# A change to a kernel

A Trainium2 kernel in raw Bass. Each change is traced through the code before it is run; then its result is given, and at the end why.

## The inputs

From the reference program:

~~~python
D_MODEL = 1024
BATCH = 1
SEQ = 1024
DEPTH = 1
HEAD_DIM = 64
FOX_HEADS = 8
FOX_WIDTH = FOX_HEADS * HEAD_DIM
MLSTM_HEADS = 8
MLSTM_QK_DIM = 32
MLSTM_V_DIM = 64
MLSTM_QK_WIDTH = MLSTM_HEADS * MLSTM_QK_DIM
MLSTM_V_WIDTH = MLSTM_HEADS * MLSTM_V_DIM
MIX_WIDTH = FOX_WIDTH + MLSTM_V_WIDTH
CONV_WIDTH = 4
FOX_BLOCK = 128
MLSTM_CHUNK = 64
SPLIT_WIDTHS = (FOX_WIDTH, FOX_WIDTH, FOX_WIDTH, FOX_HEADS,
                MLSTM_QK_WIDTH, MLSTM_QK_WIDTH, MLSTM_V_WIDTH,
                MLSTM_HEADS, MLSTM_HEADS, MLSTM_V_WIDTH)
IN_PROJ_WIDTH = sum(SPLIT_WIDTHS)
N_EXPERTS = 32
TOP_K = 4
D_EXPERT = D_MODEL
SWIGLU_ALPHA = 1.702
SWIGLU_LIMIT = 7.0
MOE_BLOCK = 128
NORM_EPS = 1e-5
kernel_name = "hymba_fox_mlstm_moe_layer"
_drawn_inputs = setup_inputs
def setup_inputs(seed: int = 0) -> dict:
    key = jax.random.key(seed)
    ks = jax.random.split(key, 20)
    n = jax.random.normal
    L = DEPTH
    return {
        "x": n(ks[0], (BATCH, SEQ, D_MODEL), jnp.float32),
        "attn_norm_w": 1.0 + 0.02 * n(ks[1], (L, D_MODEL), jnp.float32),
        "w_in": n(ks[2], (L, D_MODEL, IN_PROJ_WIDTH), jnp.float32) * D_MODEL ** -0.5,
        "fox_f_bias": 3.0 + 0.5 * n(ks[3], (L, FOX_HEADS), jnp.float32),
        "fox_q_norm_w": 1.0 + 0.02 * n(ks[4], (L, HEAD_DIM), jnp.float32),
        "fox_k_norm_w": 1.0 + 0.02 * n(ks[5], (L, HEAD_DIM), jnp.float32),
        "fox_out_norm_w": 1.0 + 0.02 * n(ks[6], (L, FOX_WIDTH), jnp.float32),
        "mlstm_conv_w": 0.5 * n(ks[7], (L, CONV_WIDTH, 2 * MLSTM_QK_WIDTH), jnp.float32),
        "mlstm_i_bias": 0.1 * n(ks[8], (L, MLSTM_HEADS), jnp.float32),
        "mlstm_f_bias": 3.0 + 0.5 * n(ks[9], (L, MLSTM_HEADS), jnp.float32),
        "mlstm_out_norm_w": 1.0 + 0.02 * n(ks[10], (L, MLSTM_V_WIDTH), jnp.float32),
        "w_out": n(ks[11], (L, MIX_WIDTH, D_MODEL), jnp.float32) * MIX_WIDTH ** -0.5,
        "moe_norm_w": 1.0 + 0.02 * n(ks[12], (L, D_MODEL), jnp.float32),
        "router_w": n(ks[13], (L, D_MODEL, N_EXPERTS), jnp.float32) * D_MODEL ** -0.5,
        "router_b": 0.01 * n(ks[14], (L, N_EXPERTS), jnp.float32),
        "expert_w_gate_up": n(ks[15], (L, N_EXPERTS, D_MODEL, 2 * D_EXPERT), jnp.float32) * D_MODEL ** -0.5,
        "expert_b_gate_up": 0.01 * n(ks[16], (L, N_EXPERTS, 2 * D_EXPERT), jnp.float32),
        "expert_w_down": n(ks[17], (L, N_EXPERTS, D_EXPERT, D_MODEL), jnp.float32) * D_EXPERT ** -0.5,
        "expert_b_down": 0.01 * n(ks[18], (L, N_EXPERTS, D_MODEL), jnp.float32),
    }
def setup_inputs(seed=0):
    import zlib
    import numpy as np
    out = dict(_drawn_inputs(seed))
    spreads = {}
    factors = {'mlstm_i_bias': 8.0, 'expert_b_gate_up': 8.0, 'expert_b_down': 8.0}
    for name, (base, spread) in spreads.items():
        noise = np.random.default_rng([zlib.crc32(name.encode()), seed]).standard_normal(out[name].shape)
        drawn = base * np.exp(spread * noise) if base else spread * noise
        out[name] = __import__('jax').numpy.asarray(drawn.astype(out[name].dtype))
    for name, factor in factors.items():
        out[name] = (out[name] * factor).astype(out[name].dtype)
    return out
~~~

## The kernel

This version passes the check below. Parts that the changes do not touch are left out, as marked.

~~~python
import math
import concourse.bass as bass
from concourse import mybir
P = 128
D = 1024
S = 1024
TT = S // P
KT = D // P
H = 8
HD = 64
QK = 32
AUG = HD + 2
SC = 2 * HD
VA = HD + 1
NE = 32
TOPK = 4
CH = 512
# ... lines 18 to 27 left out
GU = 4
HC = CH // 2
C_FQ, C_FK, C_FV, C_FF, C_MQ, C_MV, C_MI, C_MF, C_MO = 0, 512, 1024, 1536, 1544, 2056, 2568, 2576, 2584
def layer_kernel(nc, A, out):
    f32, f32r, i32, u32 = mybir.dt.float32, mybir.dt.float32r, mybir.dt.int32, mybir.dt.uint32
    ALU, ACT, AX = mybir.AluOpType, mybir.ActivationFunctionType, mybir.AxisListType
    X = AX.X
# ... lines 35 to 66 left out
    ident = ext.take("ident", [P, P])
    A_CONST = ext.at
    ones = ext.take("ones", [P, P])
    before = ext.take("before", [P, P])
# ... lines 71 to 85 left out
    MY = Region(A_RAW, 16 * KB).take("MY", [P, TT, CH])
# ... lines 87 to 108 left out
    KA = r3x.take("KA", [P, H, S], f32r)
    KB_ = r3x.take("KB", [P, H, S], f32r)
    CROW, MROW, STK = HD, HD + 2, HD + 2 + 2 * H
# ... lines 112 to 137 left out
    bank_pairs = [nc.alloc_psum_tensor(f"banks{2 * i}_{2 * i + 1}", [P, 2 * CH], f32) for i in range(4)]
    ps = [bank_pairs[i // 2][:, (i % 2) * CH:(i % 2 + 1) * CH] for i in range(8)]
    def pair(i, n):
        return bank_pairs[i][:, 0:n]
# ... lines 142 to 144 left out
    dV, dMV, dMO = dram("dV", [S, CH]), dram("dMV", [S, CH]), dram("dMO", [S, CH])
# ... lines 146 to 157 left out
    def sem(name):
        held.append(nc.alloc_semaphore(name))
# ... lines 160 to 165 left out
    def tok(t):
        return slice(t * P, (t + 1) * P)
    def bc(ap, shape):
        return ap.broadcast_to(shape)
# ... lines 170 to 175 left out
        def link(ins):
            n[0] += 1
            ins.then_inc(s, 1)
            eng.wait_ge(s, n[0])
# ... lines 180 to 221 left out
        FREED.append((READER[kind], len([x for x in OUTS[:i + 1] if READER[x[0]] == READER[kind]])))
# ... lines 223 to 230 left out
    def stage12():
# ... lines 232 to 264 left out
        with nc.Block() as block:
            @block.sync
            def _(sp):
# ... lines 268 to 280 left out
                def values(t):
# ... lines 282 to 286 left out
                    sp.dma_start(VAU[:, t % 2, :, 0:HD], dMV[tok(t), :].rearrange("p (h d) -> p h d", h=H)).then_inc(s_v[t % 2], 16)
# ... lines 288 to 325 left out
                def raw_rows(j):
# ... lines 327 to 336 left out
                    if 3 <= j < EARLY + 3:
                        t = j - 3
                        sp.wait_ge(s_free["act"], FREED[OUT_OF["kt", (t, 1)]][1])
                        sp.dma_start(KA[0:HD, :, tok(t)].bitcast(f32), KB_[0:HD, :, tok(t)].bitcast(f32)).then_inc(s_kaug, 16)
                    if j == 4:
                        sp.wait_ge(s_out, OUT_OF["v", 3] + 1)
                        sp.dma_start(KA[CROW:CROW + 2, :, 0:CH].bitcast(f32), dC[:, :, 0:CH]).then_inc(s_kaug, 16)
# ... lines 344 to 386 left out
            def _(pool):
# ... lines 388 to 411 left out
                pool.memset(VAU[:, :, :, HD:VA], 1.0).then_inc(s_init, 1)
# ... lines 413 to 416 left out
                pool.tensor_scalar(qkw[:, 0, :], qkw[:, 0, :], HD ** -0.5, None, ALU.mult).then_inc(s_c, 1)
# ... lines 418 to 422 left out
                def root(x):
# ... lines 424 to 427 left out
                    inv_root(pool, link, rsq[:, i % 2], ssq[:, i % 2], HD).then_inc(s_rsq, 1)
# ... lines 429 to 433 left out
                def weigh_keys(t):
# ... lines 435 to 439 left out
                    pool.tensor_tensor(kw[:].rearrange("p (h d) -> p h d", h=H), KTOK[:, t % 2].rearrange("p (h d) -> p h d", h=H),
                                       bc(ex[:, 1, t].unsqueeze(2), [P, H, QK]), ALU.mult).then_inc(s_kw, 1)
                def exponents(t):
                    pool.wait_ge(s_mx[t % 2], 16 * (t // 2 + 1))
                    pool.tensor_tensor(MBC[:, t % 2], bc(causalT[:].unsqueeze(1), [P, H, P]), MBC[:, t % 2], ALU.subtract).then_inc(s_Dm, 1)
# ... lines 445 to 478 left out
            def _(act):
                link = chain(act, "s1_act")
                def split_hi(n, q):
# ... lines 482 to 487 left out
                    act.activation(WH1[:, 2 * q:2 * q + 2], RW[:, 2 * q:2 * q + 2], ACT.Copy).then_inc(s_whi, 1)
# ... lines 489 to 504 left out
                def spread(t):
# ... lines 506 to 509 left out
                    for h in range(H):
                        rows = slice(32 * (h % 4), 32 * (h % 4) + 32)
                        last = act.activation(QZ[rows, h], QKT[rows, h // 4, tok(t)], ACT.Copy)
                    last.then_inc(s_qz, 1)
                def piece(t, s):
# ... lines 515 to 520 left out
                    if s == 1 and t < TT:
# ... lines 522 to 524 left out
                        act.activation(KTOK[:, t % 2].rearrange("p (g c) -> p g c", g=2), pair(1, 2 * CH).rearrange("p (g c) -> p g c", g=2)[:, :, CH - P:CH], ACT.Copy).then_inc(s_ktok, 1)
# ... lines 526 to 548 left out
                act.activation(GH[:], graw[:], ACT.Copy).then_inc(s_ghi, 1)
# ... lines 550 to 558 left out
                for j in range(TT):
# ... lines 560 to 566 left out
                    act.activation(U[:, j // 2, 3 + (j % 2) * CH:3 + (j % 2 + 1) * CH], ps[4 + o % RING][:], ACT.Copy).then_inc(s_free["act"], 1)
# ... lines 568 to 570 left out
                act.activation(cneg[0:H], R[0:H], ACT.Copy, scale=-1.0).then_inc(s_cn, 1)
                for b in range(2):
                    act.wait_ge(s_tr, b + 1)
                    act.activation(TR[:, 4 * b:4 * b + 4, :].rearrange("p t c -> p (t c)"), ps[b][:], ACT.Copy).then_inc(s_e, 1)
                sigmoid(2)
                sigmoid(3)
                def rounded(x):
# ... lines 578 to 584 left out
                    act.activation(parts[:, :, 0 if x[0] == "k" else 1], stage[:, STAGE_OF[x] % SR], ACT.Copy).then_inc(s_hq, 1)
                def keys_out(t):
                    for g in range(2):
                        o = OUT_OF["kt", (t, g)]
                        act.wait_ge(s_out, o + 1)
                        act.activation(KB_[:, 4 * g:4 * g + 4, tok(t)], ps[4 + o % RING][:].rearrange("p (h c) -> p h c", h=4), ACT.Copy).then_inc(s_free["act"], 1)
# ... lines 591 to 615 left out
            def _(dve):
# ... lines 617 to 652 left out
                def squares(t):
                    dve.wait_ge(s_ysq, t + 1)
                    dve.tensor_reduce(ysum[:, t % 2], ysq.rearrange("p (h c) -> p h c", h=H), X, ALU.add).then_inc(s_ysum, 1)
# ... lines 656 to 663 left out
                def state(t):
                    dve.wait_ge(s_upd, t + 1)
                    for h in range(H):
                        j, g = h % 4, h // 4
                        rows, cols = slice(32 * j, 32 * j + 32), slice(j * VA, (j + 1) * VA)
# ... lines 669 to 671 left out
                def quotient(t):
# ... lines 673 to 679 left out
                    dve.tensor_tensor(MY[:, t].rearrange("p (h d) -> p h d", h=H), num[:, :, 0:HD], bc(d.unsqueeze(2), [P, H, HD]), ALU.mult).then_inc(s_y, 1)
# ... lines 681 to 695 left out
                def sums(x):
# ... lines 697 to 700 left out
                    dve.tensor_reduce(ssq[:, i % 2], sq[:].rearrange("p (h c) -> p h c", h=H), X, ALU.add).then_inc(s_ssq, 1)
                def normed(x):
# ... lines 703 to 705 left out
                    dve.tensor_tensor(stage[:, STAGE_OF[x] % SR], ps[4 + o % RING][:].rearrange("p (h c) -> p h c", h=H),
                                      bc(rsq[:, i % 2].unsqueeze(2), [P, H, HD]), ALU.mult).then_inc(s_free["dve"], 1)
# ... lines 708 to 781 left out
            def _(pe):
# ... lines 783 to 836 left out
                def update(t):
                    pe.wait_ge(s_kw, t + 1)
                    pe.wait_ge(s_num, t + 1)
                    for g in range(2):
                        last = pe.matmul(ps[2 + g][:, 0:4 * VA], kw[:, g * P:(g + 1) * P], VAU[:, t % 2, 4 * g:4 * g + 4].rearrange("p h c -> p (h c)"), start=True, stop=True)
                    last.then_inc(s_upd, 1)
# ... lines 843 to 872 left out
                for g in range(2):
# ... lines 874 to 876 left out
                    cols = slice(g * CH, (g + 1) * CH)
# ... lines 878 to 882 left out
                def turn_keys(t):
                    pe.wait_ge(s_kraw[t % 2], 16 * (t // 2 + 1))
                    for g in range(2):
# ... lines 886 to 888 left out
                        for i in range(4):
                            last = pe.transpose(ps[4 + o % RING][:, i * P:(i + 1) * P], KRAW[t % 2][:, 4 * g + i].rearrange("p a d -> p (a d)"), ident[:])
                        last.then_inc(s_out, 1)
                def inside(u, hf):
                    piece(*slot(2 * u + hf))
                    if hf == 1 and early_keys(u) is not None:
# ... lines 895 to 901 left out
    QA = r3x.take("QA", [P, 2, H, CH], f32r)
    QB = r3x.take("QB", [P, 2, H, CH], f32r)
    MIX = Region(A_RAW + 16 * KB, 16 * KB).take("MIX", [P, TT, CH])
    r3r = Region(A_RAW + 32 * KB, 16 * KB)
    qks = [r3r.take("qks0", [P, 2, H, 2, HD]), Region(A_RAW + 24 * KB, 8 * KB).take("qks1", [P, 2, H, 2, HD])]
    OE = r3r.take("OE", [P, 2, CH])
    r3t = Region(A_TR, 4 * KB)
    fw = r3t.take("fw", [P, CH])
    sq4 = r3t.take("sq4", [P, 2, 4, HD])
    r3e = Region(E0, left - (E0 - A_E))
    VT = r3e.take("VT", [P, TT, H, VA])
# ... lines 913 to 916 left out
    causTR = r3e.take("causTR", [P, P], f32r)
    mcol = r3e.take("mcol", [P, 2, STK], f32r)
# ... lines 919 to 933 stand in the diff
    LASTS = {UNIT_OF[s, h, 4 * s + 3]: s * H + h for s in range(2) for h in range(H)}
    NHEAD = 2 * H
    def split_after(u):
        q, r = divmod(u - UNIT_OF[1, 5, 2], 6)
# ... lines 938 to 959 stand in the diff
        if rows_after(u_) is not None:
            TURNS.append(("rows", rows_after(u_)))
        if turned_after(u_) is not None:
            TURNS.append(("out", turned_after(u_)))
# ... lines 964 to 969 stand in the diff
            for q in range(4):
                sp.dma_start(WRAW[c][:, 2 * q:2 * q + 2], w_out[:, 2 * q:2 * q + 2, c * CH:(c + 1) * CH]).then_inc(s_wr[c][q], 16)
    def vin(t):
        return qks[t % 4 // 2][:, 0, 4 * (t % 2):4 * (t % 2) + 4].rearrange("p h a d -> p (h a d)")
# ... lines 974 to 980 left out
    WRAW.append(r4x.take("WRAW1", [P, KT, CH]))
# ... lines 982 to 1079 left out
    def load_half(sp, c, e, hf):
        for g in range(2):
            ks = slice(hf * HK + 2 * g, hf * HK + 2 * g + 2)
            if c < GU:
                at = (c % 2) * D + (c // 2) * CH
                src = w_gu[bass.ds(e, 1), :, ks, at:at + CH]
            else:
                src = w_dn[bass.ds(e, 1), :, ks, (c - GU) * CH:(c - GU + 1) * CH]
            sp.dma_start(RAW[:, c % 3, ks], src.rearrange("a p k n -> p (a k) n")).then_inc(s_raw[c % 3][hf], 16)
# ... lines 1089 to 1093 left out
    def bias_rows(rows, j):
        return rows[:, j * CH:(j + 1) * CH]
    def split_hi(act, i, hf):
        ks = slice(hf * HK, (hf + 1) * HK)
        act.activation(VH[:, i, ks], RAW[:, i, ks], ACT.Copy).then_inc(s_hi, 1)
    def split_lo(dve, i, hf, rounded):
        dve.wait_ge(s_hi, rounded)
        ks = slice(hf * HK, (hf + 1) * HK)
# ... lines 1102 to 1109 left out
    HI, LO = (slice(0, P), slice(P, NW)), (slice(NW + UN, 2 * NW), slice(NW, NW + UN))
    token_bank = (pair(3, KT * P), ps[4])
    s_blocks, s_turns = nc.alloc_semaphore("s6_blocks"), nc.alloc_semaphore("s6_turns")
    s_xT, s_xhi, s_x = (nc.alloc_semaphore("s6_" + n) for n in ("xT", "xhi", "x"))
    def tokens(pe, h):
        for k in range(KT if h == 0 else HK):
            last = pe.transpose(token_bank[h][:, k * P:(k + 1) * P], xg[:, h, k * P:(k + 1) * P], ident[:])
# ... lines 1117 to 1124 left out
    def tokens_hi(act, h, count):
        act.wait_ge(s_xT, count)
        act.activation(token_part(HI, h), turned_rows(h), ACT.Copy).then_inc(s_xhi, 1)
# ... lines 1128 to 1130 left out
    def stage3():
        def s3(n):
            return sem("s3_" + n)
        s_ld, s_vl = [[s3(f"ld{i}{b}") for b in range(2)] for i in range(2)], [s3(f"vl{b}") for b in range(4)]
        s_one = s3("one")
        s_fw, s_aug, s_const, s_hots, s_vt = (s3(n) for n in ("outw", "aug", "const", "hots", "vt"))
# ... lines 1137 to 1143 stand in the diff
        held.extend([*s_wr[0], *s_wr[1]])
        s_wb, s_rw, s_xr, s_st = s4("wb"), s4("rw"), [s4("x0"), s4("x1")], [s4("st0"), s4("st1")]
        s_sh = [s4("sh0"), s4("sh1")]
# ... lines 1147 to 1158 left out
        def on_sync(sp):
            def tile(t):
                for i, src in ((1, dQ), (0, dK)):
                    if i == 0 and t < EARLY:
                        continue
                    if i == 0 and t == EARLY:
                        sp.wait_ge(s_vt, TT)
# ... lines 1166 to 1181 stand in the diff
            sp.wait_ge(s_S, UNIT_OF[1, H // 2, 0])
            load_out_weights(sp)
            sp.wait_ge(s_vt, TT)
            sp.wait_ge(s_T, TURN_OF["prep", TT - 1, 3] + 1)
# ... lines 1186 to 1188 left out
            sp.wait_ge(s_T, TURN_OF["out", NHEAD - 1] + 1)
# ... lines 1190 to 1224 left out
        def on_gpsimd(pool):
            link = chain(pool, "s3_pool")
            pool.tensor_copy(causR[:], causal[:])
            pool.tensor_copy(identR[:], ident[:]).then_inc(s_const, 1)
            link(pool.memset(hots[:], 0.0))
            for at in (MROW, MROW + H):
                link(pool.affine_select(out=hots[:], in_=hots[:], compare_op=ALU.not_equal, fill=1.0,
# ... lines 1232 to 1238 stand in the diff
            def head(n):
                return MIX[:, 4 * (n // H):4 * (n // H) + 4, (n % H) * HD:(n % H + 1) * HD]
            def squares(n):
# ... lines 1242 to 1244 left out
                pool.tensor_tensor(sq4[:, n % 2], head(n), head(n), ALU.mult).then_inc(s_sq, 1)
            def finish(n):
# ... lines 1247 to 1249 left out
                link(inv_root(pool, link, fsum[:, n % 2], fsum[:, n % 2], HD))
                link(pool.tensor_tensor(head(n), head(n), bc(fsum[:, n % 2].unsqueeze(2), [P, 4, HD]), ALU.mult))
                pool.tensor_tensor(head(n), head(n), bc(fw[:, (n % H) * HD:(n % H + 1) * HD].unsqueeze(1), [P, 4, HD]), ALU.mult).then_inc(s_mix, 1)
            def values_in(t):
                pool.wait_ge(s_vl[t % 4], 16 * (t // 4 + 1))
# ... lines 1255 to 1260 stand in the diff
                    keys(*x)
                n = turned_after(u)
                if n is not None:
# ... lines 1264 to 1271 left out
            pool.wait_ge(s_T, TURN_OF["out", NHEAD - 1] + 1)
# ... lines 1273 to 1328 left out
            gather(pool, 1)
            for i in range(2):
                pool.wait_ge(s_st[i], 16 * HT)
# ... lines 1332 to 1353 stand in the diff
                act.wait_ge(s_S, u + 1)
                if u >= 2:
                    act.wait_ge(s_pv, u - 1)
                act.activation(PR[:, u % 2, 0:n], ps[2 + u % 2][:, 0:n], ACT.Exp).then_inc(s_P, 1)
            def out_of(n):
                act.wait_ge(s_pv, [u for u in LASTS if LASTS[u] == n][0] + 1)
# ... lines 1360 to 1375 stand in the diff
                    exponent(u + 1)
                if prepared_after(u):
                    prepared(*prepared_after(u))
                if rows_after(u) is not None:
                    rows(rows_after(u))
# ... lines 1381 to 1383 left out
                if q is not None:
                    act.wait_ge(s_wr[0][q], 16)
                    act.activation(WH[:, 0, 2 * q:2 * q + 2], WRAW[0][:, 2 * q:2 * q + 2], ACT.Copy).then_inc(s_whi, 1)
            out_of(NHEAD - 1)
            def mixed_hi(t):
# ... lines 1389 to 1391 left out
                act.activation(XT[:, t % 2, 0].rearrange("p k c -> p (k c)"), pair(1 if t == 0 else 3, D), ACT.Copy).then_inc(s_mhi, 1)
            act.wait_ge(s_S, NU)
            mixed_hi(0)
            for q in range(4):
                act.wait_ge(s_wr[1][q], 16)
                act.activation(WH[:, 1, 2 * q:2 * q + 2], WRAW[1][:, 2 * q:2 * q + 2], ACT.Copy).then_inc(s_whi1, 1)
            def turned_out(t, g):
# ... lines 1399 to 1401 left out
                act.activation(h2T[:, 4 * g:4 * g + 4].rearrange("p k c -> p (k c)"), ps[4 + g], ACT.Copy).then_inc(s_h2T, 1)
# ... lines 1403 to 1411 left out
            def gates_kept(u):
                act.wait_ge(s_gT, u + 1)
                act.activation(GT[0:3 * NE], ps[4][0:3 * NE, P:2 * P], ACT.Copy).then_inc(s_gt, 1)
            def bias_out(u, c, bank):
# ... lines 1416 to 1418 left out
                act.activation(yd[:, c * CH:(c + 1) * CH], bank, ACT.Copy).then_inc(s_yd, 1)
            for t in range(TT):
# ... lines 1421 to 1433 left out
                if t == 1:
                    act.wait_ge(s_bd, 48)
                    act.activation(bd3[0:3 * NE], bdr[0:3 * NE], ACT.Copy).then_inc(s_bhi, 1)
                if t == 2:
                    act.wait_ge(s_bt, 1)
                    act.wait_ge(s_mix, NHEAD)
                    act.activation(btab[:], braw[:], ACT.Copy).then_inc(s_bt, 1)
# ... lines 1441 to 1458 left out
            for q in range(2):
                act.activation(btT[:, :, 4 * q:4 * q + 4], ps[q][:, 0:8 * NE].rearrange("p (g i e) -> p g i e", g=2, i=4), ACT.Copy).then_inc(s_btT, 1)
# ... lines 1461 to 1467 left out
            for t in range(TT):
# ... lines 1469 to 1471 left out
                act.activation(tokR[:, t % 2], oneR[:, t % 2], ACT.Copy, scale=tokid[:, t:t + 1]).then_inc(s_tok_r, 1)
# ... lines 1473 to 1484 left out
        def on_vector(dve):
            link = chain(dve, "s3_dve")
            def queries(t, i):
                g = i % 2
                dve.wait_ge(s_ta, BY_ACT["prep", t, i] + 1)
# ... lines 1490 to 1502 stand in the diff
                if m % HALF == 0:
                    dve.wait_ge(s_mcol, r - 1)
# ... lines 1505 to 1511 stand in the diff
                biggest_of = nmax[:, r % 2, heads]
                m = mcol[:, r % 2, MROW + heads.start:MROW + heads.stop]
                link(dve.tensor_copy(m, biggest_of))
                dve.tensor_tensor(mcol[:, r % 2, MROW + H + heads.start:MROW + H + heads.stop], biggest_of, m.bitcast(f32), ALU.subtract).then_inc(s_mcol, 1)
# ... lines 1516 to 1522 stand in the diff
            def sums(n):
                dve.wait_ge(s_sq, n + 1)
                if n >= 2:
# ... lines 1526 to 1544 stand in the diff
                    outputs(n)
                if turned_after(u - 2) is not None:
                    sums(turned_after(u - 2))
                q = split_after(u)
                if q is not None:
                    dve.wait_ge(s_whi, q + 1)
                    dve.tensor_tensor(WL[:, 0, 2 * q:2 * q + 2], WRAW[0][:, 2 * q:2 * q + 2], WH[:, 0, 2 * q:2 * q + 2].bitcast(f32), ALU.subtract).then_inc(s_wlo0, 1)
            def mixed_lo(t):
                dve.wait_ge(s_mhi, t + 1)
                dve.tensor_tensor(XT[:, t % 2, 1].rearrange("p k c -> p (k c)"), pair(1 if t == 0 else 3, D), XT[:, t % 2, 0].bitcast(f32).rearrange("p k c -> p (k c)"), ALU.subtract).then_inc(s_mlo, 1)
            def route(t):
# ... lines 1556 to 1562 left out
                ks = slice(t * TOPK, (t + 1) * TOPK)
                link(dve.tensor_copy(ixf[:, ks], ix8[:, t, 0:TOPK]))
                link(dve.tensor_tensor(sel[:, ks], bc(iotaE[:].unsqueeze(1), [P, TOPK, NE]), bc(ixf[:, ks].unsqueeze(2), [P, TOPK, NE]), ALU.is_equal))
                link(dve.tensor_reduce(selF[:, t], sel[:, ks].rearrange("p k e -> p e k"), X, ALU.add))
                dve.tensor_copy(selS[:, t], selF[:, t]).then_inc(s_sel, 1)
            def residual(t, c):
# ... lines 1569 to 1573 left out
                cols = slice(c * CH, (c + 1) * CH)
# ... lines 1575 to 1581 left out
            for q in range(4):
                dve.wait_ge(s_whi1, q + 1)
                ks = slice(2 * q, 2 * q + 2)
# ... lines 1585 to 1589 left out
            dve.tensor_tensor(rw[:], rw[:], bc(wbT[:].unsqueeze(2), [P, KT, NE]), ALU.mult).then_inc(s_rww, 1)
# ... lines 1591 to 1595 left out
            for t in range(TT):
# ... lines 1597 to 1610 left out
                if t in (3, 4):
                    dve.wait_ge(s_bt, 2)
                    at = 32 if t == 3 else 96
                    rows = slice(at, at + NE)
# ... lines 1615 to 1638 left out
            link(dve.tensor_tensor(prod[:].rearrange("p (t k) e -> p t k e", k=TOPK), sel[:].rearrange("p (t k) e -> p t k e", k=TOPK), bc(rank[:].unsqueeze(2), [P, TT, TOPK, NE]), ALU.mult))
            link(dve.tensor_reduce(posf[:], prod[:], X, ALU.add))
# ... lines 1641 to 1644 left out
            for t in range(TT):
                ks = slice(t * TOPK, (t + 1) * TOPK)
                if t >= 2:
                    dve.wait_ge(s_tok_r, t - 1)
                dve.tensor_tensor(oneR[:, t % 2], bc(iotaR[:].unsqueeze(1), [P, TOPK, UN]), bc(posr[:, ks].unsqueeze(2), [P, TOPK, UN]), ALU.is_equal).then_inc(s_one_r, 1)
                if t >= 2:
                    dve.wait_ge(s_list, t - 1)
                dve.tensor_tensor(oneU[:, t % 2], bc(iotaU[:].unsqueeze(1), [P, TOPK, NUM]), bc(posu[:, ks].unsqueeze(2), [P, TOPK, NUM]), ALU.is_equal).then_inc(s_one_u, 1)
# ... lines 1653 to 1656 left out
            link(dve.tensor_reduce(entf[:, 0:1], le[:], X, ALU.add))
            link(dve.tensor_scalar(entf[:, 0:1], entf[:, 0:1], float(NE - 1), None, ALU.min))
            dve.tensor_scalar(diag[:], ident[:, 0:SSB + 1], entf[:, 0:1], None, ALU.mult).then_inc(s_diag, 1)
# ... lines 1660 to 1664 left out
            link(dve.tensor_reduce(entf[:, 1:2], ns[:], X, ALU.add))
            link(dve.tensor_tensor(hot[:], be[:], hot[:], ALU.mult))
            link(dve.tensor_reduce(entf[:, 3:4], hot[:], X, ALU.add))
# ... lines 1668 to 1673 left out
            dve.tensor_scalar(hot_e[:], bc(rowkey[:].unsqueeze(2), [P, 2, P]), expert[:, 0:1], None, ALU.is_equal)
# ... lines 1675 to 1678 left out
            link(dve.tensor_scalar(ahead, iotaU[0:1, 0:SSB], se[0:1, NE - 1:NE], -float(SSB), ALU.add, ALU.add))
            dve.tensor_scalar(turns[:], ahead, 0.0, None, ALU.max).then_inc(s_turns, 1)
            for h in range(2):
# ... lines 1682 to 1689 stand in the diff
                        pe.wait_ge(s_o, x[1] + 1)
            def prepare(t, i):
                n = TURN_OF["prep", t, i]
                if t >= 3:
                    pe.wait_ge(s_ld[i // 2][t % 2], 16 * ((t - (3 if i >= 2 else EARLY)) // 2 + 1))
                free_turn(n)
# ... lines 1696 to 1718 stand in the diff
            def maximum(m):
# ... lines 1720 to 1726 stand in the diff
                    pe.wait_ge(s_qa, 2 * (t - 4) + h // 4 + 1)
                q = QA[0:MROW, t // 4, h, tok(t % 4)]
                for g in range(2):
                    n = min((t + 1) * P - g * CH, CH)
                    o = ps[g]
                    pe.matmul(o[:, 0:n], q, KA[0:MROW, h, g * CH:g * CH + n], start=True, stop=g == 0)
                pe.matmul(o[:, n - P:n], identR[:], causR[:], start=False, stop=True).then_inc(s_mx, 1)
            def rows(r):
# ... lines 1735 to 1741 stand in the diff
                n = CH - c0
# ... lines 1743 to 1751 stand in the diff
                o = ps[2 + u % 2][:, 0:n]
                pe.matmul(o, KA[0:STK, h, tok(j)], QA[0:STK, s, h, c0:CH], start=True, stop=False)
                last = pe.matmul(o, KB_[:, h, tok(j)], QB[:, s, h, c0:CH], start=False, stop=j < 4 * s)
# ... lines 1755 to 1757 left out
            def values(u):
# ... lines 1759 to 1761 left out
                if h == 0:
                    pe.wait_ge(s_vt, j + 1)
# ... lines 1764 to 1766 left out
                pe.matmul(ps[4 + n % 2][0:VA, c0:CH], VT[:, j, h], PR[:, u % 2, 0:CH - c0], start=j == 0, stop=j == 4 * s + 3).then_inc(s_pv, 1)
            def turn_out(n):
                k = TURN_OF["out", n]
# ... lines 1770 to 1798 stand in the diff
                    prepare(*prepared_after(u))
                if rows_after(u) is not None:
                    rows(rows_after(u))
                if turned_after(u) is not None:
                    turn_out(turned_after(u))
                values(u)
            def mixed(t):
# ... lines 1806 to 1813 left out
                for k in range(KT):
                    src = MIX[:, t, k * P:(k + 1) * P] if k < 4 else MY[:, t, (k - 4) * P:(k - 3) * P]
                    last = pe.transpose((ps[2 + k // 4] if t == 0 else ps[6 + k // 4])[:, (k % 4) * P:(k % 4 + 1) * P], src, ident[:])
                last.then_inc(s_M, 1)
            def gates_turned(u):
                pe.wait_ge(s_G, u + 1)
                pe.transpose(ps[4][0:3 * NE, P:2 * P], G3[:].bitcast(f32).rearrange("p j e -> p (j e)"), ident[:]).then_inc(s_gT, 1)
# ... lines 1821 to 1890 left out
            for g in range(2):
                for i in range(2 * GU):
                    a, j = i // 4, i % 4
                    rows, at = slice(64 * a, 64 * a + NE), g * CH + j * P
# ... lines 1895 to 1931 left out
    def stage6():
# ... lines 1933 to 1995 left out
        def on_gpsimd(pool):
# ... lines 1997 to 2001 left out
            def biases(at, e, count):
# ... lines 2003 to 2005 left out
                pool.tensor_scalar(hot_e[:], bc(rowkey[:].unsqueeze(2), [P, 2, P]), ecur[:, 0:1], None, ALU.is_equal).then_inc(s_hot, 1)
# ... lines 2007 to 2070 left out
        def on_scalar(act):
            def act_hi(s, a):
                act.wait_ge(s_aT, s * G2 + (a + 1) * 4)
                act.activation(A2[:, 4 * a:4 * a + 4, HI[0]], ps[4 + a].rearrange("p (k c) -> p k c", k=4), ACT.Copy, scale=1.0 / ALPHA).then_inc(s_ahi, 4)
            def block_hi(s, i):
                act.wait_ge(s_a, s * G2 + (2 + i + 1))
                act.activation(A2[:, i, HI_ALL], qa[:, (i % 2) * HC:(i % 2) * HC + NW], ACT.Copy, scale=1.0 / ALPHA).then_inc(s_ahi, 1)
# ... lines 2078 to 2116 left out
            def wide(s):
# ... lines 2118 to 2137 left out
                for c in range(GU, NCH):
                    act.wait_ge(s_mm, s * N4 + (4 * c + 4))
                    kept, moved = of_left(c)
                    act.activation(lo2[kept], ps[2 * (c % 2) + 1][moved], ACT.Copy).then_inc(s_fo, 1)
# ... lines 2142 to 2375 left out
~~~

## The check

Each version is built for the chip and then run in the instruction-level simulator with its race detector on. The run must end, and the outputs must be finite and agree with the reference within bounds. A version can fail by a data race, a semaphore race, a deadlock, NaN or inf, wrong values, a read of memory that it has not written, or a refusal by the build. The simulator fills memory that was never written with NaN and refuses most reads of bytes that still belong to an earlier tile. The race detector takes semaphore waits and drains, with what follows from them, as order. Queue order serves between TensorE's matmuls and transposes, except in the row-tile case below; on another engine it does not order a compute instruction's write after an earlier compute instruction's read, whatever the distance. It also counts as data races, when nothing orders them, two engines on one PSUM bank and 32-partition quadrant, reads included; two matmuls from different row tiles of one tiling mode into one bank and quadrant; and two Pool instructions in which different Q7 cores both read or both write the same 16 partitions, the cores being counted from each operand's start partition. A wait on an engine's compute instruction covers its earlier compute instructions. Most reads of SBUF or PSUM bytes last written under another tensor's name are refused, padding included.

## Change 1, to the kernel above

~~~diff
--- before.py
+++ after.py
@@ -919,15 +919,23 @@
     nmax = r3e.take("nmax", [P, 2, H])
     rl = r3e.take("rl", [P, 2, 4])
     fsum = r3e.take("fsum", [P, 2, 4])
-    GROUPS = [(t, h, n) for t, n in ((0, 8), (1, 4), (2, 2), (3, 2)) for h in range(0, H, n)]
+    HALF = H // 2
+    GROUPS = [(t, h0 + h, n) for h0 in (0, HALF) for t, n in ((0, 4), (1, 4), (2, 2), (3, 2)) for h in range(0, HALF, n)]
+    NOW = len(GROUPS) // 2
+    def group_pair(g):
+        return g % 2 if g < NOW else 0
+    def group_row(g):
+        t, h, n = GROUPS[g]
+        return 4 * (h // HALF) + t
     def group_view(g):
         t, h, n = GROUPS[g]
-        per = n // 2
-        w = bank_pairs[g % 3].rearrange("p (b c) -> p b c", b=2)[:, :, 0:per * (t + 1) * P]
-        return w.rearrange("p b (h c) -> p (b h) c", h=per) if t < 2 else w
-    HALF = H // 2
+        if t < 2:
+            return pair(group_pair(g), n * (t + 1) * P).rearrange("p (h c) -> p h c", h=n)
+        return bank_pairs[group_pair(g)].rearrange("p (b c) -> p b c", b=2)[:, :, 0:(t + 1) * P]
+    def heads_of(r):
+        return slice(HALF * (r // 4 % 2), HALF * (r // 4 % 2) + HALF)
     def later_maximum(m):
-        return 4 + m // HALF, 4 + m // HALF % 4, HALF * (m // (4 * HALF)) + m % HALF
+        return 8 + m // HALF, 4 + m // HALF % 4, HALF * (m // (4 * HALF)) + m % HALF
     UNITS = [(s, h, j) for s in range(2) for h in range(H) for j in range(4 * s + 4)]
     UNIT_OF = {x: u for u, x in enumerate(UNITS)}
     NU = len(UNITS)
@@ -938,22 +946,19 @@
         return q if r == 0 and 0 <= q < 4 else None
     def maxima_after(u):
         if u < 28:
-            return range(4 * u // 7, 4 * (u + 1) // 7)
+            return range(max(0, u - 12), max(0, u - 11))
         return range(16 + (u - 28) // 2, 17 + (u - 28) // 2) if u < 60 and u % 2 == 0 else range(0)
+    def group_after(u):
+        return {2: 6, 3: 7, 5: 8, 6: 9, 8: 10, 10: 11}.get(u)
+    PREPS = {0: (0, 3), 1: (1, 3), 2: (2, 3), 3: (3, 3), 4: (4, 2), 5: (4, 3)}
+    PREPS.update({u: (5 + n // 4, n % 4) for n, u in enumerate((8, 10, 11, 12, 14, 15, 16, 17, 18, 19, 20, 21))})
     def prepared_after(u):
-        k = u // 7
-        return (5 + k, u % 7 // 2) if u < 21 and u % 7 % 2 == 0 else None
+        return PREPS.get(u)
     def rows_after(u):
-        return {8: 4, 15: 5, 22: 6, 29: 7, 36: 8, 44: 9, 52: 10, 60: 11}.get(u)
+        return {5: 4, 6: 5, 9: 6, 12: 7, 17: 8, 21: 9, 25: 10, 29: 11, 36: 12, 44: 13, 52: 14, 60: 15}.get(u)
     def turned_after(u):
         return LASTS.get(u - 2)
-    TURNS = [("prep", t, i) for t in range(2) for i in (2, 3)]
-    for t_ in range(4):
-        if t_ + 2 <= 4:
-            TURNS.extend(("prep", t_ + 2, i) for i in (2, 3))
-        if t_ >= 1:
-            TURNS.append(("rows", t_ - 1))
-    TURNS.append(("rows", 3))
+    TURNS = [("prep", t, 2) for t in range(4)] + [("rows", t) for t in range(4)]
     for u_ in range(NU):
         if prepared_after(u_):
             TURNS.append(("prep", *prepared_after(u_)))
@@ -964,6 +969,8 @@
     TURNS.append(("out", NHEAD - 1))
     TURN_OF = {x: n for n, x in enumerate(TURNS)}
     BY_ACT = {x: n for n, x in enumerate(x for x in TURNS if x[0] != "out")}
+    def turn_bank(n):
+        return ps[4 + n % 4] if n < 8 else ps[6 + n % 2]
     s_wr = [[nc.alloc_semaphore(f"s4_raw{c}{q}") for q in range(4)] for c in range(2)]
     def load_out_weights(sp):
         for c in range(2):
@@ -1137,7 +1144,7 @@
         s_T, s_ta, s_ka, s_qa = s3("T"), s3("turn_act"), s3("ka"), s3("qa")
         s_mx, s_nmax, s_mcol, s_S, s_P, s_pv = s3("mx"), s3("nmax"), s3("mcol"), s3("S"), s3("P"), s3("pv")
         s_whi = s3("whi")
-        s_first = s3("first_queries")
+        s_first, s_ones = s3("first_queries"), s3("ones_late")
         s_oe, s_o, s_sq, s_fsum, s_mix = s3("oe"), s3("o"), s3("sq"), s3("fsum"), s3("mix")
         def s4(n):
             return sem("s4_" + n)
@@ -1166,16 +1173,20 @@
                     if t >= 5:
                         sp.wait_ge(s_T, TURN_OF["prep", t - 2, 2 * i + 1 if t >= EARLY + 2 else 3] + 1)
                     sp.dma_start(qks[t % 2][:, i].rearrange("p h a d -> p (h a d)"), src[tok(t), :]).then_inc(s_ld[i][t % 2], 16)
+            def values_tile(t):
+                if t >= 4:
+                    sp.wait_ge(s_vt, t - 3)
+                sp.dma_start(vin(t), dV[tok(t), :]).then_inc(s_vl[t % 4], 16)
             tile(3)
             tile(4)
+            for t in range(4):
+                values_tile(t)
             sp.dma_start(KA[CROW:CROW + 2, :, CH:S].bitcast(f32), dC[:, :, CH:S]).then_inc(s_aug, 16)
             sp.wait_ge(s_hots, 1)
             for h in range(H):
                 sp.dma_start(KA[MROW:STK, h].bitcast(f32).rearrange("p (r c) -> p r c", c=P), bc(hots[MROW:STK, h].unsqueeze(1), [2 * H, TT, P])).then_inc(s_aug, 16)
-            for t in range(TT):
-                if t >= 4:
-                    sp.wait_ge(s_vt, t - 3)
-                sp.dma_start(vin(t), dV[tok(t), :]).then_inc(s_vl[t % 4], 16)
+            for t in range(4, TT):
+                values_tile(t)
             sp.dma_start(fw[:], A["fox_out_norm_w"][0].partition_broadcast(P)).then_inc(s_fw, 16)
             for t in range(5, TT):
                 tile(t)
@@ -1232,7 +1243,9 @@
                                         base=-at, pattern=[[-1, H], [0, P]], channel_multiplier=1))
             pool.sem_inc(s_hots, 1)
             pool.tensor_copy(causTR[:], causalT[:]).then_inc(s_const, 1)
-            pool.memset(VT[:, :, :, HD:VA], 1.0)
+            link(pool.memset(VT[:, :, :, HD:VA], 1.0))
+            pool.memset(QA[CROW:CROW + 2, 0, HALF:H].bitcast(f32), 1.0).then_inc(s_ones, 1)
+            pool.wait_ge(s_ones, 1)
             def keys(t, g):
                 pool.wait_ge(s_ta, BY_ACT["prep", t, g] + 1)
                 pool.tensor_copy(KA[0:HD, 4 * g:4 * g + 4, tok(t)], KB_[0:HD, 4 * g:4 * g + 4, tok(t)]).then_inc(s_ka, 1)
@@ -1255,6 +1268,10 @@
                 pool.tensor_copy(VT[:, t, :, 0:HD], vin(t).rearrange("p (h d) -> p h d", h=H)).then_inc(s_vt, 1)
             for t in range(TT):
                 values_in(t)
+            pool.wait_ge(s_vt, TT)
+            pool.wait_ge(s_T, TURN_OF["prep", 2, 3] + 1)
+            pool.memset(QA[CROW:CROW + 2, 1].bitcast(f32), 1.0).then_inc(s_ones, 1)
+            pool.wait_ge(s_ones, 2)
             for u in range(NU):
                 x = prepared_after(u)
                 if x and x[1] < 2:
@@ -1332,22 +1349,27 @@
             for j in range(2):
                 pool.dma_start(dG[:, j * NE:(j + 1) * NE].rearrange("(t p) e -> p t e", p=P), G[:]).then_inc(s_sc, 16)
         def on_scalar(act):
+            def first_queries(t, i):
+                n = TURN_OF["prep", t, i]
+                act.wait_ge(s_T, n + 1)
+                g = i % 2
+                src = turn_bank(n).rearrange("p (h c) -> p h c", h=4)
+                act.activation(QA[0:HD, 0, 4 * g:4 * g + 4, tok(t)], src[HD:P], ACT.Copy).then_inc(s_first, 1)
             def prepared(t, i):
                 n = TURN_OF["prep", t, i]
                 act.wait_ge(s_T, n + 1)
                 g = i % 2
-                src = ps[6 + n % 2][:].rearrange("p (h c) -> p h c", h=4)
+                src = turn_bank(n).rearrange("p (h c) -> p h c", h=4)
                 if i < 2:
                     act.activation(KB_[:, 4 * g:4 * g + 4, tok(t)], src, ACT.Copy).then_inc(s_ta, 1)
                     return
-                if t < 4:
-                    act.activation(QA[0:HD, t // 4, 4 * g:4 * g + 4, tok(t % 4)], src[HD:P], ACT.Copy).then_inc(s_first, 1)
+                if t < 4 and i == 3:
+                    first_queries(t, i)
                 act.activation(QB[:, t // 4, 4 * g:4 * g + 4, tok(t % 4)], src, ACT.Copy).then_inc(s_ta, 1)
             def rows(r):
                 n = TURN_OF["rows", r]
                 act.wait_ge(s_T, n + 1)
-                heads = slice(0, H) if r < 4 else slice(HALF * (r // 8), HALF * (r // 8) + HALF)
-                act.activation(QA[CROW:STK, min(r // 4, 1), heads, tok(r % 4)], bc(ps[6 + n % 2][CROW:STK, 0:P].unsqueeze(1), [STK - CROW, heads.stop - heads.start, P]), ACT.Copy).then_inc(s_ta, 1)
+                act.activation(QA[CROW:STK, r // 8, heads_of(r), tok(r % 4)], bc(turn_bank(n)[CROW:STK, 0:P].unsqueeze(1), [STK - CROW, HALF, P]), ACT.Copy).then_inc(s_ta, 1)
             def exponent(u):
                 s, h, j = UNITS[u]
                 n = CH - P * max(0, j - 4 * s)
@@ -1360,16 +1382,12 @@
                 if n >= 2:
                     act.wait_ge(s_T, TURN_OF["out", n - 2] + 1)
                 act.activation(OE[0:VA, n % 2], ps[4 + n % 2][0:VA], ACT.Copy).then_inc(s_oe, 1)
-            for t in range(2):
-                for i in (2, 3):
-                    prepared(t, i)
             for t in range(4):
-                if t + 2 <= 4:
-                    for i in (2, 3):
-                        prepared(t + 2, i)
-                if t >= 1:
-                    rows(t - 1)
-            rows(3)
+                first_queries(t, 2)
+            for t in range(4):
+                prepared(t, 2)
+            for t in range(4):
+                rows(t)
             exponent(0)
             for u in range(NU):
                 if u + 1 < NU:
@@ -1490,13 +1508,14 @@
                 dve.tensor_copy(QA[0:HD, t // 4, 4 * g:4 * g + 4, tok(t % 4)], QB[HD:P, t // 4, 4 * g:4 * g + 4, tok(t % 4)]).then_inc(s_qa, 1)
             def biggest_of_group(g):
                 t, h, n = GROUPS[g]
+                r = group_row(g)
                 dve.wait_ge(s_mx, g + 1)
-                if t >= 2 and h == 0:
-                    dve.wait_ge(s_mcol, t - 1)
-                dve.tensor_reduce(nmax[:, t % 2, h:h + n], group_view(g), X, ALU.max, negate=True).then_inc(s_nmax, 1)
-                if h + n == H:
+                if r >= 2 and h % HALF == 0:
+                    dve.wait_ge(s_mcol, r - 1)
+                dve.tensor_reduce(nmax[:, r % 2, h:h + n], group_view(g), X, ALU.max, negate=True).then_inc(s_nmax, 1)
+                if (h + n) % HALF == 0:
                     dve.wait_ge(s_nmax, g + 1)
-                    columns_of(t, slice(0, H))
+                    columns_of(r, heads_of(r))
             def biggest(m):
                 r, t, h = later_maximum(m)
                 dve.wait_ge(s_mx, len(GROUPS) + m + 1)
@@ -1505,7 +1524,7 @@
                 dve.tensor_reduce(nmax[:, r % 2, h:h + 1], pair(0, (t + 1) * P), X, ALU.max, negate=True).then_inc(s_nmax, 1)
                 if m % HALF == HALF - 1:
                     dve.wait_ge(s_nmax, len(GROUPS) + m + 1)
-                    columns_of(r, slice(h + 1 - HALF, h + 1))
+                    columns_of(r, heads_of(r))
             def columns_of(r, heads):
                 if r >= 2:
                     dve.wait_ge(s_T, TURN_OF["rows", r - 2] + 1)
@@ -1516,7 +1535,7 @@
             def outputs(n):
                 k = TURN_OF["out", n]
                 dve.wait_ge(s_T, k + 1)
-                b = ps[6 + k % 2][:, 0:4 * VA].rearrange("p (t c) -> p t c", t=4)
+                b = turn_bank(k)[:, 0:4 * VA].rearrange("p (t c) -> p t c", t=4)
                 link(dve.reciprocal(rl[:, n % 2], b[:, :, HD]))
                 dve.tensor_tensor(MIX[:, 4 * (n // H):4 * (n // H) + 4, (n % H) * HD:(n % H + 1) * HD], b[:, :, 0:HD],
                                   bc(rl[:, n % 2].unsqueeze(2), [P, 4, HD]), ALU.mult).then_inc(s_o, 1)
@@ -1526,19 +1545,18 @@
                     dve.wait_ge(s_mix, n - 1)
                 dve.tensor_reduce(fsum[:, n % 2], sq4[:, n % 2], X, ALU.add).then_inc(s_fsum, 1)
             for t in range(4):
-                dve.memset(QA[CROW:CROW + 2, 0, :, tok(t)].bitcast(f32), 1.0).then_inc(s_one, 1)
+                dve.memset(QA[CROW:CROW + 2, 0, 0:HALF, tok(t)].bitcast(f32), 1.0).then_inc(s_one, 1)
             link(dve.memset(mcol[:].bitcast(f32), 0.0))
             link(dve.memset(mcol[:, :, CROW:CROW + 2].bitcast(f32), 1.0))
-            for g in range(len(GROUPS)):
+            for g in range(NOW):
                 biggest_of_group(g)
-            for i in (2, 3):
-                queries(4, i)
-            dve.memset(QA[CROW:CROW + 2, 1].bitcast(f32), 1.0).then_inc(s_one, 1)
             for u in range(NU):
+                if group_after(u) is not None:
+                    biggest_of_group(group_after(u))
                 for m in maxima_after(u):
                     biggest(m)
                 x = prepared_after(u)
-                if x and x[1] >= 2:
+                if x and x[0] >= 4 and x[1] >= 2:
                     queries(*x)
                 n = turned_after(u)
                 if n is not None:
@@ -1682,8 +1700,8 @@
                 tokens_lo(dve, h, h + 1)
         def on_tensor(pe):
             def free_turn(n):
-                if n >= 2:
-                    x = TURNS[n - 2]
+                if n >= 4:
+                    x = TURNS[n - 4 if n < 8 else n - 2]
                     if x in BY_ACT:
                         pe.wait_ge(s_ta, BY_ACT[x] + 1)
                     else:
@@ -1696,23 +1714,26 @@
                 for h in range(4):
                     raw = qks[t % 2][:, i // 2] if t >= 3 else QRAW[:, t]
                     src = raw[:, 4 * (i % 2) + h].rearrange("p a d -> p (a d)")
-                    last = pe.transpose(ps[6 + n % 2][:, h * P:(h + 1) * P], src, ident[:])
+                    last = pe.transpose(turn_bank(n)[:, h * P:(h + 1) * P], src, ident[:])
                 last.then_inc(s_T, 1)
             def maxima_of_group(g):
                 t, h, n = GROUPS[g]
-                per, w = n // 2, (t + 1) * P
-                if h == 0:
+                per, w = CH // P // (t + 1) if t < 2 else 1, (t + 1) * P
+                if g < NOW:
                     pe.wait_ge(s_one, t + 1)
-                if g >= 3:
-                    pe.wait_ge(s_nmax, g - 2)
-                for b in range(2):
-                    o = ps[2 * (g % 3) + b]
+                    pe.wait_ge(s_first, t + 1)
+                    if g >= 2:
+                        pe.wait_ge(s_nmax, g - 1)
+                else:
+                    pe.wait_ge(s_ones, 1)
+                    pe.wait_ge(s_first, 4 + t + 1)
+                    pe.wait_ge(s_nmax, g)
+                for b in range(n // per):
+                    o = ps[2 * group_pair(g) + b]
                     ends = o[:, 0:per * w].rearrange("p (h c) -> p h c", h=per)[:, :, t * P:w]
                     pe.matmul(ends, identR[:], bc(causR[:].unsqueeze(1), [P, per, P]), start=True, stop=False)
                     for i in range(per):
                         head = h + b * per + i
-                        if head % 4 == 0:
-                            pe.wait_ge(s_first, 2 * t + head // 4 + 1)
                         for at, to in (((0, t * P), (t * P, w)) if t else ((0, w),)):
                             last = pe.matmul(o[:, i * w + at:i * w + to], QA[0:MROW, 0, head, tok(t)], KA[0:MROW, head, at:to], start=False, stop=i == per - 1 and to == w)
                 last.then_inc(s_mx, 1)
@@ -1720,7 +1741,7 @@
                 r, t, h = later_maximum(m)
                 pe.wait_ge(s_nmax, len(GROUPS) + m)
                 if t == 4 and h == 0:
-                    pe.wait_ge(s_one, 5)
+                    pe.wait_ge(s_ones, 2)
                 if h % 4 == 0:
                     if t >= EARLY:
                         pe.wait_ge(s_ka, 2 * (t - EARLY) + h // 4 + 1)
@@ -1735,7 +1756,7 @@
                 n = TURN_OF["rows", r]
                 pe.wait_ge(s_mcol, r + 1)
                 free_turn(n)
-                pe.transpose(ps[6 + n % 2][0:STK, 0:P], mcol[:, r % 2].bitcast(f32), ident[:]).then_inc(s_T, 1)
+                pe.transpose(turn_bank(n)[0:STK, 0:P], mcol[:, r % 2].bitcast(f32), ident[:]).then_inc(s_T, 1)
             def scores(u):
                 s, h, j = UNITS[u]
                 c0 = P * max(0, j - 4 * s)
@@ -1743,9 +1764,9 @@
                 if u >= 2:
                     pe.wait_ge(s_P, u - 1)
                 if h == 0 and j == 0:
-                    pe.wait_ge(s_ta, BY_ACT["rows", 4 * s + 3] + 1)
-                if s == 1 and h == HALF and j == 0:
-                    pe.wait_ge(s_ta, BY_ACT["rows", 11] + 1)
+                    pe.wait_ge(s_ta, BY_ACT["rows", 8 * s + 3] + 1)
+                if h == HALF and j == 0:
+                    pe.wait_ge(s_ta, BY_ACT["rows", 8 * s + 7] + 1)
                 if u == 0:
                     pe.wait_ge(s_aug, 16 * (1 + H))
                     pe.wait_ge(s_const, 2)
@@ -1770,29 +1791,23 @@
                 pe.wait_ge(s_oe, n + 1)
                 free_turn(k)
                 for t in range(4):
-                    last = pe.transpose(ps[6 + k % 2][:, t * VA:(t + 1) * VA], OE[0:VA, n % 2, tok(t)], ident[0:VA, 0:VA])
+                    last = pe.transpose(turn_bank(k)[:, t * VA:(t + 1) * VA], OE[0:VA, n % 2, tok(t)], ident[0:VA, 0:VA])
                 last.then_inc(s_T, 1)
-            for t in range(2):
-                for i in (2, 3):
-                    prepare(t, i)
-            for i in range(8):
-                pe.matmul(ps[5], KA[0:HD, 0, tok(0)], KA[0:HD, 0, 0:CH], start=True, stop=True)
+            for t in range(4):
+                prepare(t, 2)
             pe.wait_ge(s_const, 1)
-            pe.wait_ge(s_one, 1)
-            for t in range(4):
-                for g, of in enumerate(GROUPS):
-                    if of[0] == t:
-                        maxima_of_group(g)
-                if t + 2 <= 4:
-                    for i in (2, 3):
-                        prepare(t + 2, i)
-                if t >= 1:
-                    rows(t - 1)
-            rows(3)
+            for g in range(NOW):
+                maxima_of_group(g)
+                if g in (2, 3):
+                    rows(g - 2)
+            for t in (2, 3):
+                rows(t)
             scores(0)
             for u in range(NU):
                 if u + 1 < NU:
                     scores(u + 1)
+                if group_after(u) is not None:
+                    maxima_of_group(group_after(u))
                 for m in maxima_after(u):
                     maximum(m)
                 if prepared_after(u):
~~~

### Trace

1. The diff, in order.
 - `GROUPS`, `NOW`, `group_pair`, `group_row`, `group_view`: regroup the first-half maxima on PSUM pairs 0 and 1.
 - `later_maximum`: r starts at 8. `maxima_after`, `group_after`, `PREPS`, `rows_after`, `TURNS`: a new schedule.
 - `turn_bank`: banks 4..7 for n<8, then 6 and 7.
 - `s_ones` added. SP: four value tiles load earlier.
 - Pool: memsets of QA rows 64..65, for s=0 heads 4..7 and for all of s=1.
 - ACT: `first_queries`, `rows` by half.
 - DVE: groups by row, no early `queries(4, i)`, smaller memsets.
 - PE: `free_turn`, group waits, `scores` waits, prologue.

2. Group list. h0=0 gives (0,0,4),(1,0,4),(2,0,2),(2,2,2),(3,0,2),(3,2,2), so `NOW` is 6. Groups 6..11 repeat this at heads 4 and up. For t=0, `per` is 4: one bank, 512 columns, view [P,4,128]. For t=1, `per` is 2: two banks, view 4×256=1024, contiguous. For t=3, `per` is 1: 512 columns in each bank. Matmul placement and view agree, and each bank begins with its `start=True` matmul before the accumulating ones.

3. Do the group banks collide with anything? Groups 0..5 alternate pairs 0 and 1; PE waits `s_nmax >= g-1` for g>=2, the reduce of g-2. Groups 6 and up use pair 0 and wait `s_nmax >= g`. `maximum` also uses banks 0 and 1 and waits 12+m. Scores use banks 2 and 3, which group 5 used last. `scores(0)` waits for rows 3 in `s_ta`; rows(3) needs `s_mcol >= 4`, which follows group 5's reduce. Closed.

4. Turn banks. Turns 0..3 (preps) and 4..7 (rows) take banks 4..7. `free_turn(4)` looks at TURNS[0] and turn 8 (bank 6) at TURNS[6] (rows 2, bank 6). Both are right. For turn 0, ACT reads the bank twice, in `first_queries(0,2)` and later in `prepared(0,2)`. Only the second increments `s_ta`, and a wait on it covers the earlier one. `values(0)` writes bank 4, last read by ACT in rows(0). The wait for PR (through `s_P`, lines partly left out) follows an exponent issued after all four rows. Closed.

5. Does `BY_ACT` match ACT's order? TURNS has preps (0..3,2), rows 0..3, then prep, rows, out per u. ACT issues four `prepared`, four `rows`, then the same per u. `first_queries` increments only `s_first`: 1..4 in the prologue and 5..8 at u=0..3. Group 6 (u=2) needs 5, group 7 needs 6, groups 8 and 9 need 7, groups 10 and 11 need 8. All are issued earlier.

6. Prologue deadlock? PE after g=2 issues rows(0), which needs mcol 1 from group 0 and `s_ta` 1. DVE's group 3 completes r=2 and `columns_of(2)` waits for rows(0), already issued. PE's g=5 needs nmax 4, incremented before `columns_of(2)`. DVE's group 5 completes r=3 and waits for rows(1), issued after g=3. The cycle does not close.

7. Middle schedule. Group 9 at u=6 completes r=6 and needs rows(4), issued at u=5. Group 11 at u=10 completes r=7 and needs rows(5), at u=6. rows(7) at u=12 precedes `scores(16)` at u=15, which waits on it. m=0..15 run at u=12..27. m=3 (u=15) needs rows(6) from u=9; m=15 (u=27) needs rows(9) from u=21; rows(11) is at u=29, before `scores(32)` at u=31. m=16..31 run at u=28..58, rows(15) at 60, `scores(64)` at 63. No wait points forward.

8. Inputs of the later maxima. m=0 (t=4) needs `s_qa` 1, from `queries(4,2)` at u=4. m=4 (u=16) needs `s_qa` 3 from `queries(5,2)` at u=11, and the first key increment from u=8. m=12 (u=24) needs `queries(7,2)` at u=20 and keys(7,0) at u=18. The DVE condition `x[0] >= 4` drops (0..3,3), so the `s_qa` numbering is kept. `s_mcol` grows as r=0,1,…,15, matching `rows(r)`'s r+1.

9. nmax and mcol reuse. nmax slot r%2 is rewritten after `s_mcol >= r-1` on the first group of each row, and mcol after the transpose of row r-2. Could stale columns of the other heads spoil the scores? mcol begins at 0.0, stale values are finite, and `hots` has ones only at MROW+h and MROW+H+h of head h, so they meet zeros.

10. Rows of ones. DVE fills heads 0..3 of s=0 (`s_one`), Pool heads 4..7 (`s_ones` 1), and both are waited for before their groups. ACT's rows 4..7 overwrite those bytes after s_mx, s_nmax, s_mcol, s_T. For s=1, PE waits `s_ones` 2 at m=0, before rows 8. `wait_ge(s_one, 5)` is gone with its fifth increment.

11. Pool core conflict? A memset starting at partition 64 is counted from core 0, while a full-height memset reaches partitions 64..79 by core 4. The Trainium skill, in "GPSIMD Engine Reference", says that consecutive Pool instructions are no barrier between Q7 cores. The VT memset is now inside `link`, and `wait_ge(s_ones, 1)` follows the first new memset. The second has `wait_ge(s_vt, TT)` before and `wait_ge(s_ones, 2)` after. Every side is fenced.

12. Does that Pool wait hang? It needs prep(2,3), turn 10, at PE u=2. PE by then needs `s_vt` 1 and 2, `s_ones` 1, `s_const` 2 and the aug DMAs, all available earlier. Pool's first `keys` in the loop is at u=8.

13. QRAW is read longer now: heads 4..7 of tiles 0..2 at u=0..2. Its placement is left out. QA s=1 is memset only after prep(2,3); QB s=1 and the DVE queries write after turn 12. QA s=0 was memset without any such wait before, so its bytes cannot hold it. PR's placement is left out too, and PR is now written before these reads; no printed line shows an overlap.

14. SP buffers. tile(5), i=1, overwrites qks[1][:,1] after prep(3,3), at u=3. tile(6) waits for prep(4,3) at u=5; tile(7) for prep(5,3) at u=12 and prep(5,1) at u=10. Early value tiles 0..3 go to the `[:,0]` halves, apart from tiles 3 and 4 in `[:,1]`. tile(5), i=0, still waits for `s_vt` TT. prep(5,0) at u=8 gets its data.

15. Output turns. out 0 is turn 15 at u=5; turn 17 (prep(5,0)) waits `s_o` 1, which DVE gives at u=5. DVE's `sums(0)` at u=7 needs Pool's squares at u=5, which no key copy holds up.

16. Weighing: no fault found. The riskiest new access is the Pool memset of QA s=1 beside QRAW reads and other Pool cores; `wait_ge(s_vt, TT)` and `wait_ge(s_T, TURN_OF["prep", 2, 3] + 1)` before it and `wait_ge(s_ones, 2)` after it close it. What stays open is the unseen placement of QRAW against PR. The forecast is that the version passes.

Verdict before the run: it passes the check (chance of passing: 83 in 100).

### Result

The version passed the check. It also gave the right result on a Trainium2 chip.

## Why change 1 passed

A near version failed with a data race:

~~~text
RaceCondition: Serialization hazard (Pool instruction with Q7 core 4 writing SBUF partitions 64-79 then Pool instruction with Q7 core 0 writing SBUF partitions 64-79): the earlier instruction is Pool instruction #152 and engine Pool is only synchronized with Pool instructions through #150 when the current instruction issues; two Q7 cores both reading, or both writing, the same 16 SBUF partitions at the same time can corrupt data and hang the Pool engine (seen on trn2 hardware). Make the Pool engine wait for the earlier instruction's completion before it issues the current one.
Earlier instruction:
[cut]
~~~

From that version to this one:

~~~diff
--- before.py
+++ after.py
@@ -1244,6 +1244,7 @@
             pool.sem_inc(s_hots, 1)
             pool.tensor_copy(causTR[:], causalT[:]).then_inc(s_const, 1)
-            pool.memset(VT[:, :, :, HD:VA], 1.0)
+            link(pool.memset(VT[:, :, :, HD:VA], 1.0))
             pool.memset(QA[CROW:CROW + 2, 0, HALF:H].bitcast(f32), 1.0).then_inc(s_ones, 1)
+            pool.wait_ge(s_ones, 1)
             def keys(t, g):
                 pool.wait_ge(s_ta, BY_ACT["prep", t, g] + 1)
@@ -1268,5 +1269,8 @@
             for t in range(TT):
                 values_in(t)
+            pool.wait_ge(s_vt, TT)
+            pool.wait_ge(s_T, TURN_OF["prep", 2, 3] + 1)
             pool.memset(QA[CROW:CROW + 2, 1].bitcast(f32), 1.0).then_inc(s_ones, 1)
+            pool.wait_ge(s_ones, 2)
             for u in range(NU):
                 x = prepared_after(u)
~~~

The change moves the filling of the ones rows to Pool for heads 4..7 of QA's first half and for all of its second half. Those memsets start at `CROW`, partition 64, so their Q7 cores are counted from there and core 0 writes partitions 64-79. A full-height Pool write such as `pool.memset(VT[:, :, :, HD:VA], 1.0)` reaches the same partitions with core 4. The deciding rule comes from the message and the statement of the check: two Pool instructions in which different Q7 cores both write the same 16 partitions need a wait or an explicit drain, with what follows from them, to order the second after the first. The Trainium skill ("GPSIMD Engine Reference") adds that consecutive Pool instructions are no barrier between cores.

This version puts `link` around the VT memset and `pool.wait_ge(s_ones, 1)` after the first new memset. It puts `pool.wait_ge(s_vt, TT)` before the second and `pool.wait_ge(s_ones, 2)` after it. The near version lacks all four. Its message, core 4 then core 0 with Pool synchronized only through #150 while #152 is the earlier one, fits the unlinked VT memset followed by the QA memset; that pair is likely, since the instructions are cut. The last `values_in` copy followed by the second memset has the same shape. One more added wait, on `s_T`, orders the `QA[..., 1]` memset after PE's late tile reads. What that one alone prevents was not run.

The trace in hindsight. Step 11 decided it: it counted core 0 against core 4 on partitions 64..79 and found the wait on each side of both new memsets. The recounts hold: prep(2,3) is turn 10, out 0 is turn 15, prep(5,0) is turn 17, unit 64 is issued at u=63 and `rows(15)` at u=60. Step 13 rested on the left-out placement of QRAW and PR, and partly inferred it from the old memset of QA's first half; the pass settles that doubt for this build and these inputs. Step 4 leaned on partly left-out lines for the PR wait.

To carry over. When a Pool instruction starting at a nonzero partition is added among full-height Pool instructions, count the Q7 cores from each operand's start and, wherever different cores both read or both write the same 16 partitions, find a completion wait or an explicit drain between the two instructions, before it and after it.
